# Finer-grained weight prefetch in the first expert batches, and rearranged whole-room and end-of-stream weight loads

A Trainium2 kernel in raw Bass, reviewed for correctness before it was run.

## The reference

~~~python
import math
import jax, jax.numpy as jnp
from jax import lax
import numpy as np
D_MODEL = 1024
BATCH = 1
SEQ = 256
DEPTH = 1
CHUNK = 64
D_MIX = D_MODEL
D_SSM = D_MIX // 2
SSM_GROUP = 16
N_SSM_GROUPS = D_SSM // SSM_GROUP
SSM_STATE = 64
D_ATT = D_MIX - D_SSM
HEAD_DIM = 64
N_HEADS = D_ATT // HEAD_DIM
Q_BLOCK = 128
N_EXPERTS = 64
TOP_K = 8
N_EXPERT_GROUPS = 8
TOPK_GROUPS = 4
D_EXPERT = 256
D_SHARED = 256
ROUTED_SCALE = 2.5
TOKEN_BLOCK = 128
EPS = 1e-6
DT_MIN = 1e-3
DT_MAX = 1e-1
LAMBDA_RE_MAX = -1e-4
kernel_name = "hymba_s5_stickbreak_moe_block"
def rms_norm(x, g):
    xf = x.astype(jnp.float32)
    y = xf * lax.rsqrt(jnp.mean(xf * xf, axis=-1, keepdims=True) + EPS)
    return (y * g.astype(jnp.float32)).astype(x.dtype)
def s5_mixer(u, lam_re, lam_im, b_re, b_im, c_re, c_im, d_skip, log_step, w_glu, b_glu):
    f32 = jnp.float32
    bsz, seq, _ = u.shape
    uf = u.astype(f32)
    lam = lax.complex(jnp.minimum(lam_re.astype(f32), LAMBDA_RE_MAX), lam_im.astype(f32))
    step = jnp.exp(log_step.astype(f32))[:, None]
    lam_bar = jnp.exp(lam * step)
    b_mat = lax.complex(b_re.astype(f32), b_im.astype(f32))
    b_bar = ((lam_bar - 1.0) / lam)[..., None] * b_mat
    c_mat = lax.complex(c_re.astype(f32), c_im.astype(f32))
    n_chunks = seq // CHUNK
    u_c = uf.reshape(bsz, n_chunks, CHUNK, N_SSM_GROUPS, SSM_GROUP).transpose(1, 2, 0, 3, 4)
    a_chunk = jnp.broadcast_to(lam_bar, (CHUNK, bsz, N_SSM_GROUPS, SSM_STATE))
    def combine(left, right):
        a_l, b_l = left
        a_r, b_r = right
        return a_r * a_l, a_r * b_l + b_r
    def chunk_step(h0, u_blk):
        bu = jnp.einsum('cbgh,gph->cbgp', u_blk.astype(jnp.complex64), b_bar)
        bu = bu.at[0].add(lam_bar * h0)
        _, states = lax.associative_scan(combine, (a_chunk, bu), axis=0)
        y = jnp.einsum('cbgp,ghp->cbgh', states, c_mat).real
        return states[-1], y
    h0 = jnp.zeros((bsz, N_SSM_GROUPS, SSM_STATE), jnp.complex64)
    _, y = lax.scan(chunk_step, h0, u_c)
    y = y.transpose(2, 0, 1, 3, 4).reshape(bsz, seq, D_SSM)
    y = jax.nn.gelu(y + d_skip.astype(f32) * uf)
    y = y * jax.nn.sigmoid(y @ w_glu.astype(f32) + b_glu.astype(f32))
    return y.astype(u.dtype)
def stick_breaking_attention(q, k, v):
    f32 = jnp.float32
    bsz, seq, _, _ = q.shape
    qh = q.astype(f32).transpose(0, 2, 1, 3)
    kh = k.astype(f32).transpose(0, 2, 1, 3)
    vh = v.astype(f32).transpose(0, 2, 1, 3)
    scale = 1.0 / math.sqrt(HEAD_DIM)
    outs = []
    for blk in range(seq // Q_BLOCK):
        start = blk * Q_BLOCK
        end = start + Q_BLOCK
        qb = qh[:, :, start:end]
        kp = kh[:, :, :end]
        vp = vh[:, :, :end]
        z = jnp.einsum('bhqd,bhkd->bhqk', qb, kp) * scale
        t_pos = start + jnp.arange(Q_BLOCK)[:, None]
        s_pos = jnp.arange(end)[None, :]
        mask = s_pos < t_pos
        log_1m = jnp.where(mask, jax.nn.log_sigmoid(-z), 0.0)
        after = lax.cumsum(log_1m, axis=3, reverse=True) - log_1m
        w = jnp.where(mask, jnp.exp(jax.nn.log_sigmoid(z) + after), 0.0)
        outs.append(jnp.einsum('bhqk,bhkd->bhqd', w, vp))
    o = jnp.concatenate(outs, axis=2)
    return o.transpose(0, 2, 1, 3).reshape(bsz, seq, D_ATT)
def swiglu(h, w1, w3, w2):
    return (jax.nn.silu(h @ w1) * (h @ w3)) @ w2
def moe_ffn(h, w_router, router_bias, e_w1, e_w3, e_w2, s_w1, s_w3, s_w2):
    f32 = jnp.float32
    bsz, seq, d = h.shape
    ht = h.reshape(-1, d)
    n_tok = ht.shape[0]
    scores = jax.nn.sigmoid((ht @ w_router).astype(f32))
    biased = scores + router_bias.astype(f32)
    grp = biased.reshape(n_tok, N_EXPERT_GROUPS, N_EXPERTS // N_EXPERT_GROUPS)
    grp_score = jnp.sum(lax.top_k(grp, 2)[0], axis=-1)
    _, grp_idx = lax.top_k(grp_score, TOPK_GROUPS)
    grp_mask = jnp.sum(jax.nn.one_hot(grp_idx, N_EXPERT_GROUPS, dtype=f32), axis=1)
    expert_mask = jnp.repeat(grp_mask, N_EXPERTS // N_EXPERT_GROUPS, axis=1)
    sel = jnp.where(expert_mask > 0, biased, -jnp.inf)
    _, idx = lax.top_k(sel, TOP_K)
    w = jnp.take_along_axis(scores, idx, axis=1)
    w = w / jnp.sum(w, axis=-1, keepdims=True) * ROUTED_SCALE
    gate = jnp.sum(jax.nn.one_hot(idx, N_EXPERTS, dtype=f32) * w[..., None], axis=1)
    def expert_block(args):
        xb, gb = args
        a = jnp.einsum('td,edf->tef', xb, e_w1)
        b = jnp.einsum('td,edf->tef', xb, e_w3)
        act = jax.nn.silu(a) * b * gb.astype(xb.dtype)[..., None]
        return jnp.einsum('tef,efd->td', act, e_w2)
    routed = lax.map(expert_block, (ht.reshape(-1, TOKEN_BLOCK, d),
                                    gate.reshape(-1, TOKEN_BLOCK, N_EXPERTS)))
    routed = routed.reshape(n_tok, d)
    shared = swiglu(ht, s_w1, s_w3, s_w2)
    return (routed + shared).reshape(bsz, seq, d)
def setup_inputs(seed: int = 0) -> dict:
    key = jax.random.key(seed)
    ks = jax.random.split(key, 32)
    f32 = jnp.float32
    L, G, P, H = DEPTH, N_SSM_GROUPS, SSM_STATE, SSM_GROUP
    nrm = lambda k, shape, s: jax.random.normal(k, shape, f32) * s
    gain = lambda k, shape: 1.0 + 0.01 * jax.random.normal(k, shape, f32)
    d_in = D_SSM + 3 * D_ATT
    return {
        "x": jax.random.normal(ks[0], (BATCH, SEQ, D_MODEL), f32),
        "g_mix": gain(ks[1], (L, D_MODEL)),
        "w_in": nrm(ks[2], (L, D_MODEL, d_in), D_MODEL ** -0.5),
        "lam_re": -0.5 + 0.01 * jax.random.normal(ks[3], (L, G, P), f32),
        "lam_im": jnp.pi * jnp.arange(P, dtype=f32)[None, None, :]
                  + 0.01 * jax.random.normal(ks[4], (L, G, P), f32),
        "b_re": nrm(ks[5], (L, G, P, H), (2.0 * H) ** -0.5),
        "b_im": nrm(ks[6], (L, G, P, H), (2.0 * H) ** -0.5),
        "c_re": nrm(ks[7], (L, G, H, P), (2.0 * P) ** -0.5),
        "c_im": nrm(ks[8], (L, G, H, P), (2.0 * P) ** -0.5),
        "d_skip": jax.random.normal(ks[9], (L, D_SSM), f32),
        "log_step": jax.random.uniform(ks[10], (L, G), f32, math.log(DT_MIN), math.log(DT_MAX)),
        "w_glu": nrm(ks[11], (L, D_SSM, D_SSM), D_SSM ** -0.5),
        "b_glu": nrm(ks[12], (L, D_SSM), 0.01),
        "g_q": gain(ks[13], (L, HEAD_DIM)),
        "g_k": gain(ks[14], (L, HEAD_DIM)),
        "g_out_ssm": gain(ks[15], (L, D_SSM)),
        "g_out_att": gain(ks[16], (L, D_ATT)),
        "w_out": nrm(ks[17], (L, D_MIX, D_MODEL), D_MIX ** -0.5),
        "g_ffn": gain(ks[18], (L, D_MODEL)),
        "w_router": nrm(ks[19], (L, D_MODEL, N_EXPERTS), D_MODEL ** -0.5),
        "router_bias": nrm(ks[20], (L, N_EXPERTS), 0.01),
        "e_w1": nrm(ks[21], (L, N_EXPERTS, D_MODEL, D_EXPERT), D_MODEL ** -0.5),
        "e_w3": nrm(ks[22], (L, N_EXPERTS, D_MODEL, D_EXPERT), D_MODEL ** -0.5),
        "e_w2": nrm(ks[23], (L, N_EXPERTS, D_EXPERT, D_MODEL), D_EXPERT ** -0.5),
        "s_w1": nrm(ks[24], (L, D_MODEL, D_SHARED), D_MODEL ** -0.5),
        "s_w3": nrm(ks[25], (L, D_MODEL, D_SHARED), D_MODEL ** -0.5),
        "s_w2": nrm(ks[26], (L, D_SHARED, D_MODEL), D_SHARED ** -0.5),
    }
def reference(x, g_mix, w_in, lam_re, lam_im, b_re, b_im, c_re, c_im, d_skip, log_step,
              w_glu, b_glu, g_q, g_k, g_out_ssm, g_out_att, w_out, g_ffn, w_router,
              router_bias, e_w1, e_w3, e_w2, s_w1, s_w3, s_w2):
    bsz, seq, _ = x.shape
    h = x
    for l in range(DEPTH):
        hn = rms_norm(h, g_mix[l])
        proj = hn @ w_in[l]
        u, q, k, v = jnp.split(proj, [D_SSM, D_SSM + D_ATT, D_SSM + 2 * D_ATT], axis=-1)
        y_ssm = s5_mixer(u, lam_re[l], lam_im[l], b_re[l], b_im[l], c_re[l], c_im[l],
                         d_skip[l], log_step[l], w_glu[l], b_glu[l])
        q = rms_norm(q.reshape(bsz, seq, N_HEADS, HEAD_DIM), g_q[l])
        k = rms_norm(k.reshape(bsz, seq, N_HEADS, HEAD_DIM), g_k[l])
        v = v.reshape(bsz, seq, N_HEADS, HEAD_DIM)
        y_att = stick_breaking_attention(q, k, v).astype(h.dtype)
        mixed = jnp.concatenate([rms_norm(y_ssm, g_out_ssm[l]),
                                 rms_norm(y_att, g_out_att[l])], axis=-1)
        h = h + mixed @ w_out[l]
        h = h + moe_ffn(rms_norm(h, g_ffn[l]), w_router[l], router_bias[l], e_w1[l],
                        e_w3[l], e_w2[l], s_w1[l], s_w3[l], s_w2[l])
    return h
_drawn_inputs = setup_inputs
def setup_inputs(seed=0):
    import zlib
    import numpy as np
    out = dict(_drawn_inputs(seed))
    spreads = {}
    factors = {}
    for name, (base, spread) in spreads.items():
        noise = np.random.default_rng([zlib.crc32(name.encode()), seed]).standard_normal(out[name].shape)
        drawn = base * np.exp(spread * noise) if base else spread * noise
        out[name] = __import__('jax').numpy.asarray(drawn.astype(out[name].dtype))
    for name, factor in factors.items():
        out[name] = (out[name] * factor).astype(out[name].dtype)
    return out
~~~

## The kernel before

This version passed the check below.

Parts that the change does not touch are left out, as marked.

~~~python
from contextlib import ExitStack
import numpy as np
import concourse.bass as bass
from concourse import mybir
FP32 = mybir.dt.float32
FP32R = mybir.dt.float32r
BF16 = mybir.dt.bfloat16
I32 = mybir.dt.int32
ALU = mybir.AluOpType
ACT = mybir.ActivationFunctionType
AX = mybir.AxisListType
D = 1024
T = 256
DS = 512
KT = D // 128
G, P, H = 32, 64, 16
PR = G // 2
L = 8
C = T // L
NH, DH = 8, 64
E, TOPK, NG, GE, TOPG = 64, 8, 8, 8, 4
F = 256
SLOTS = 32
EB = 4
NB = E // EB
NPAIR = EB // 2
N_FIXED = 8
N_WIDE = 4
N_SMALL = 28
N_PLAIN = E - N_FIXED - N_WIDE - N_SMALL
MAX_EXTRA = 92
assert MAX_EXTRA % EB == 0 and MAX_EXTRA >= 2 * (T // 2 * TOPK // (SLOTS + 1)) + N_SMALL
PLAIN_AT = 2 * N_WIDE
EXTRA_AT = PLAIN_AT + N_PLAIN
SMALL_AT = EXTRA_AT + MAX_EXTRA
RANKED = SMALL_AT + N_SMALL
COLS = N_FIXED + RANKED
N_AHEAD = 5
FIRST_PLAIN = (N_FIXED + PLAIN_AT) // EB + N_AHEAD
N_NORMAL = FIRST_PLAIN + N_PLAIN // EB
N_LAST = N_SMALL // EB - N_AHEAD
FIRST_BATCHES = ("plain", "plain", "small", "small", "wide", "small", "small", "wide", "small") + ("plain",) * 4
N_FIRST = len(FIRST_BATCHES)
WITH_FIRST = None
AT13 = ((0, 1, 2, 3), (6, 4, 5, 0), (1, 2, 3, 6), (5, 0, 1, 2), (3, 6),
        (5, 0, 1, 2), (3, 6, 4, 5), (1, 2), (0, 3, 6, 5), (4, 1, 2, 3),
        (0, 6, 5, 1), (4, 2, 3, 0), (6, 5, 1, 4))
SHARED_AT, SHARED_BESIDE = 4, (3, 5)
SHARED_OUT = 6
FIRST_WHOLE = 9
AT2 = ((0, 1, 2, 3), (4, 5, 0, 1), (2, 3, 4, 5), (0, 1, 2, 3), (4, 5),
       (4, 0, WITH_FIRST, WITH_FIRST), (WITH_FIRST, 0, 5, 4), (WITH_FIRST,) * 2, (0, 3, WITH_FIRST, WITH_FIRST), (WITH_FIRST,) * 4,
       (WITH_FIRST,) * 3 + (1,), (WITH_FIRST,) * 3 + (0,), (WITH_FIRST,) * 3 + (5,))
HOME13, HOME2 = (2, 3, 0, 5), (2, 3, 0, 4)
END13, END2 = ((6, 1, 4, 2), (3, 0, 5, 1)), ((WITH_FIRST,) * 3 + (2,), (WITH_FIRST, 0, 4, 1))
assert N_LAST == 2 and N_FIRST == len(AT13) == len(AT2) and FIRST_PLAIN <= N_FIRST < N_NORMAL - 1
def times(rooms, s):
    return sum(s in r for r in rooms)
LOADS_BEHIND = N_FIRST - 1 - min([times(AT13, s) for s in HOME13] + [times(AT2, s) for s in HOME2])
MAX_FULL = MAX_EXTRA // EB
LAST_COLUMNS = ((0, 512), (512, 896), (896, 1024))
LAST_BANKS = ((2, 4), (3, 5), (6, 7))
N_WARM = 15
EPS = 1e-6
ROUTED_SCALE = 2.5
BIG = 3.0e38
LIMIT = 6.0e37
TWO_PI = 2 * np.pi
PI_DOWN = 3.1415925
ROUND_MAGIC = 12582912.0
RSQRT_MAGIC = 1597463007.0
# ... lines 72 to 79 left out
def build(nc, I, out):
    ctx = ExitStack()
    with ctx:
        def sb(name, words, dt=FP32, parts=128):
            return ctx.enter_context(nc.sbuf_tensor(name, [parts, words], dt))
        def sem(name):
            return ctx.enter_context(nc.semaphore(name))
        SLOT_W = 3 * 2048
# ... lines 88 to 97 left out
        PT = nc.alloc_sbuf_tensor_at("PT", [128, 256], FP32R, offset=split_at + 4 * 2048).rearrange("p (a t) -> p a t", a=2)
        ident = sb("ident", 128)
        small = sb("small", 480)
        ps = [ctx.enter_context(nc.psum_tensor(f"bank{i}", [128, 512], FP32)) for i in range(8)]
        GAINS = 2 * KT + 14
# ... lines 103 to 105 left out
        def piece(region, words, size):
            at = taken.get(words, 0)
            taken[words] = at + size
            assert at + size <= region.shape[1], (words, at + size)
            return region[:, at:at + size]
        Et = [piece(ring, "s5", 2048) for _ in range(2)]
# ... lines 112 to 118 left out
        U = piece(ring, "s5", G * C)
        UV = U.rearrange("p (g c) -> p g c", g=G)
# ... lines 121 to 127 left out
        PW = [par(9 * PR).rearrange("p (k r) -> p k r", k=9) for _ in range(2)]
# ... lines 129 to 171 left out
        PG = rx(2 * EB * SLOTS).rearrange("p (a e s) -> p a e s", a=2, e=EB)
# ... lines 173 to 202 left out
        def weights2(it, li, s, s13):
            if s is WITH_FIRST:
                return whole2[s13], None, None
            return slot2[s] if early(it) else whole2[s13], w2_in[s], li * 16 + 16
        def rooms_of(before, loads, table, home, end=None):
            if end is not None:
                again = set(sum(table is AT13 and END13[:end] or table is AT2 and END2[:end] or (), ()))
# ... lines 210 to 281 left out
        gath_done xa xd gt_done gates_turned PT_ready up_done silu_done act_ready t_done actT_ready
        y_bank_done y_high_done y_low_done
        comb_mm out_done""".split()
        S = {n: sem(n) for n in names}
        w13_in = [sem(f"w13_in{s}") for s in range(len(room13))]
        w2_in = [sem(f"w2_in{s}") for s in range(len(room2))]
        xT_in = [sem(f"xT_in{n}") for n in range(KT // 2)]
        wu_in = [sem(f"wu_in{n}") for n in range(KT // 2)]
# ... lines 290 to 292 left out
        def chunked(ap):
            return ap.rearrange("p (c q a) -> p a q c", q=4, a=2)
        def gate_of(a, by):
            n = 2 if by == 2 else a
            return gate_col[:, n:n + 1]
        def y_bank(a):
            return 2 + 2 * a
        x_turned = I["x_turned"].rearrange("p (k t) -> p k t", k=KT)
# ... lines 301 to 304 left out
        def _(sp):
            sp.dma_start(first_in[:, :], I["first"]).then_inc(S["params_in"], 16)
            wi = I["w_in"].rearrange("n p (k c) -> n p k c", k=KT)
            for n in range(KT // 2):
                ks = slice(2 * n, 2 * n + 2)
                if n == 2:
                    sp.dma_start(bc_in, I["bc"]).then_inc(S["bc_in"], 16)
# ... lines 312 to 328 left out
            wv = I["e_w"]
            w13v, w2v = wv[:, :, 0:4096], wv[:, :, 4096:6144]
            sp.dma_start(sh_room, I["s_w13"][0]).then_inc(S["sh_in"], 16)
            sp.dma_start(room13[4][:, 2048:4096], w13v[EB + 1, :, 2048:4096]).then_inc(S["pair_in"], 16)
            def load(s, e):
                sp.dma_start(whole[s], wv[bass.ds(e, 1)].rearrange("o p w -> (o p) w")).then_inc(w13_in[s], 16)
            def load13(s, e):
                sp.dma_start(room13[s], w13v[bass.ds(e, 1)].rearrange("o p w -> (o p) w")).then_inc(w13_in[s], 16)
            def load2(s, e):
                sp.dma_start(room2[s], w2v[bass.ds(e, 1)].rearrange("o p w -> (o p) w")).then_inc(w2_in[s], 16)
            def load_batch(experts_of, before):
                for p in range(NPAIR):
                    sp.wait_ge(S["up_done"], before * NPAIR + (p + 1))
                    for e in (2 * p, 2 * p + 1):
                        load13(HOME13[e], experts_of[e])
                sp.wait_ge(S["y_bank_done"], before * 4 + 4)
                for e in range(EB):
                    load2(HOME2[e], experts_of[e])
            def load_end(one, two, plain):
                end = plain + 1
                load(1, one[1])
                load(4, one[2])
                sp.wait_ge(S["up_done"], plain * NPAIR + 1)
                load13(2, one[3])
                sp.wait_ge(S["y_bank_done"], plain * 4 + 4)
                load2(2, one[3])
                load(3, two[0])
                load13(0, two[1])
                def piece13(i, k0, k1, arrived):
                    w13 = w13v[bass.ds(two[i], 1)].rearrange("o p w -> (o p) w")
                    w = slice(512 * k0, 512 * k1)
                    sp.dma_start(room13[END13[1][i]][:, w], w13[:, w]).then_inc(arrived, 16)
                piece13(2, 0, 4, S["last13_in"])
                sp.wait_ge(S["up_done"], end * NPAIR + 2)
                piece13(3, 0, 4, S["last13_in"])
                for i in (2, 3):
                    piece13(i, 4, 6, S["last13_third_in"])
                for i in (2, 3):
                    piece13(i, 6, KT, w13_in[END13[1][i]])
                def piece2(s, e, n):
                    w = slice(2 * LAST_COLUMNS[n][0], 2 * LAST_COLUMNS[n][1])
                    sp.dma_start(room2[s][:, w], w2v[bass.ds(e, 1)].rearrange("o p w -> (o p) w")[:, w]).then_inc(last2_in[n], 16)
                piece2(0, two[1], 0)
                piece2(4, two[2], 0)
                sp.wait_ge(S["y_bank_done"], end * 4 + 4)
                piece2(1, two[3], 0)
                for n in (1, 2):
                    for i in range(1, EB):
                        piece2(END2[1][i], two[i], n)
            def expert(at):
                return sp.value_load(experts[0:1, bass.ds(at, 1)], min_val=0, max_val=E - 1)
            def listed(at, step=1):
                return [expert(at + step * s) for s in range(EB)]
            sp.wait_ge(S["y5_done"], 2)
            sp.wait_ge(S["zi_done"], NH)
            for s in range(3):
                load13(s, s)
            sp.dma_start(room13[3][:, 0:2048], w13v[3, :, 0:2048]).then_inc(w13_in[3], 16)
            for s in range(EB):
                load2(s, s)
# ... lines 389 to 391 left out
            sp.dma_start(bias_bc, I["router_bias"].to_broadcast([128, E])).then_inc(S["bias_in"], 16)
            sp.dma_start(room13[3][:, 2048:4096], w13v[EB + 3, :, 2048:4096]).then_inc(S["pair_in"], 16)
            sp.wait_ge(S["opa_done"], 4)
            sp.dma_start(room13[6][:, 2048:4096], w13v[EB, :, 2048:4096]).then_inc(S["pair_in"], 16)
            sp.dma_start(room13[5][:, 1024:2048], w13v[EB + 2, :, 1024:2048]).then_inc(S["fifth_in"], 16)
            sp.dma_start(sh2, I["s_w2"].rearrange("o (p j) n -> (o p) j n", j=2)).then_inc(S["pair_in"], 16)
            sp.wait_ge(S["ops_done"], 4)
            sp.dma_start(room13[6][:, 0:2048], w13v[EB, :, 0:2048]).then_inc(w13_in[6], 16)
            sp.dma_start(room13[5][:, 0:1024], w13v[EB + 2, :, 0:1024]).then_inc(S["fifth_in"], 16)
            sp.wait_ge(S["sh_up"], 2)
            sp.dma_start(reg_d[:, 0:2048], w13v[3, :, 2048:4096]).then_inc(S["part_in"], 16)
            sp.dma_start(room13[4][:, 0:2048], w13v[EB + 1, :, 0:2048]).then_inc(w13_in[4], 16)
            sp.wait_ge(S["up_part"], 1)
            sp.dma_start(room13[0][:, 0:2048], w13v[EB + 3, :, 0:2048]).then_inc(w13_in[0], 16)
            def half_of(home, half, e, arrived):
                w = slice(2048 * half, 2048 * half + 2048)
                sp.dma_start(home, w13v[bass.ds(e, 1)].rearrange("o p w -> (o p) w")[:, w]).then_inc(arrived, 16)
            sp.wait_ge(S["route_ready"], 1)
            e0 = expert(SMALL_AT)
            half_of(room13[1][:, 0:2048], 0, e0, S["last13_in"])
            e2 = expert(SMALL_AT + 2)
            sp.wait_ge(S["up_done"], 1)
            half_of(room13[0][:, 2048:4096], 0, e2, S["last13_in"])
            half_of(room13[1][:, 2048:4096], 1, e0, w13_in[1])
            sp.wait_ge(S["gath_done"], 4)
            sp.wait_ge(S["parts_ready"], 1)
            sp.dma_start(room13[5][:, 2048:4096], w13v[EB + 2, :, 2048:4096]).then_inc(w13_in[5], 16)
            e1 = expert(SMALL_AT + 1)
            sp.wait_ge(S["route_ready"], 2)
            load2(5, EB + 1)
            sp.wait_ge(S["up_done"], 2)
            load13(2, e1)
            half_of(room13[3][:, 0:2048], 1, e2, w13_in[3])
            e3 = expert(SMALL_AT + 3)
            sp.wait_ge(S["y_bank_done"], 4)
            load2(0, EB + 2)
            load2(1, EB + 3)
            load2(2, e0)
            load2(3, e1)
            f0, f1, f2, f3 = listed(SMALL_AT + EB)
            sp.wait_ge(S["up_done"], 3)
            load13(6, e3)
            sp.dma_start(sh_room, I["s_w13"][1]).then_inc(S["sh_in"], 16)
            half_of(room13[4][:, 2048:4096], 1, f1, S["sh_in"])
            wides = listed(0, 2)
            sp.wait_ge(S["up_done"], 4)
            load13(5, f0)
            half_of(room13[0][:, 0:2048], 0, f1, w13_in[0])
            half_of(room13[3][:, 2048:4096], 1, wides[0], S["part_in"])
            sp.wait_ge(S["y_bank_done"], 8)
            load2(4, e2)
            load2(5, e3)
            load2(0, f0)
            load2(1, f1)
            sp.wait_ge(S["up_done"], 6)
            load13(1, f2)
            load13(2, f3)
            half_of(room13[3][:, 0:2048], 0, wides[0], w13_in[3])
            load13(6, wides[1])
            sp.wait_ge(S["y_bank_done"], 12)
            load2(2, f2)
            load2(3, f3)
            load2(4, wides[0])
            load2(5, wides[1])
            e0, e1, e2, e3 = listed(SMALL_AT + 2 * EB)
            sp.wait_ge(S["up_done"], 8)
            load13(5, e0)
            load13(0, e1)
            sp.wait_ge(S["y_bank_done"], 16)
            load2(0, e1)
            load(1, e2)
            load(2, e3)
            f0, f1, f2, f3 = listed(SMALL_AT + 3 * EB)
            sp.wait_ge(S["up_done"], 9)
            load(3, f0)
            sp.wait_ge(S["up_done"], 10)
            load13(6, f1)
            sp.wait_ge(S["y_bank_done"], 20)
            load2(4, e0)
            load2(5, f2)
            half_of(room13[4][:, 2048:4096], 1, f2, S["part_in"])
            e0, e1, e2, e3 = listed(SMALL_AT + 4 * EB)
            sp.wait_ge(S["up_done"], 12)
            load13(5, f3)
            sp.wait_ge(S["sh_up"], 4)
            half_of(room13[4][:, 0:2048], 0, f2, w13_in[4])
            load13(0, e0)
            sp.wait_ge(S["y_bank_done"], 24)
            load2(4, f3)
            load2(0, f1)
            load(1, wides[2])
            load(2, wides[3])
            sp.wait_ge(S["up_done"], 14)
            load13(3, e1)
            f0, f1, f2, f3 = listed(PLAIN_AT)
            sp.wait_ge(S["y_bank_done"], 28)
            load2(3, e1)
            load(6, e2)
            load(5, e3)
            load2(0, e0)
            load(4, f0)
            sp.wait_ge(S["y_bank_done"], 32)
            load(1, f1)
            load(2, f2)
            e0, e1, e2, e3 = listed(PLAIN_AT + EB)
            sp.wait_ge(S["y_bank_done"], 36)
            load(3, f3)
            load(0, e0)
            load(6, e1)
            load(5, e2)
            sp.wait_ge(S["up_done"], 19)
            load13(1, e3)
            f0, f1, f2, f3 = listed(PLAIN_AT + 2 * EB)
            sp.wait_ge(S["y_bank_done"], 40)
            load2(1, e3)
            load(4, f0)
            load(2, f1)
            load(3, f2)
            sp.wait_ge(S["up_done"], 21)
            load13(0, f3)
            e0, e1, e2, e3 = listed(PLAIN_AT + 3 * EB)
            sp.wait_ge(S["y_bank_done"], 44)
            load2(0, f3)
            load(6, e0)
            load(5, e1)
            load(1, e2)
            sp.wait_ge(S["up_done"], 23)
            sp.dma_start(whole[4][:, 0:4096], w13v[bass.ds(e3, 1)].rearrange("o p w -> (o p) w")).then_inc(w13_in[4], 16)
            f0, f1, f2, f3 = listed(PLAIN_AT + 4 * EB)
            sp.wait_ge(S["y_bank_done"], 48)
            sp.dma_start(whole[4][:, 4096:6144], w2v[bass.ds(e3, 1)].rearrange("o p w -> (o p) w")).then_inc(w2_in[5], 16)
            load13(2, f0)
            load2(2, f0)
            load13(3, f1)
            load2(3, f1)
            load13(0, f2)
            load2(0, f2)
            sp.wait_ge(S["up_done"], 25)
            load13(5, f3)
            sp.wait_ge(S["y_bank_done"], 52)
            load2(4, f3)
            load(6, expert(SMALL_AT + N_AHEAD * EB))
            x_before = sp.value_load(n_before[0:1, :], min_val=N_NORMAL - 2, max_val=N_NORMAL - 2 + MAX_FULL)
            with sp.Fori(N_FIRST, x_before + 1) as before:
                load_batch(listed(before * EB + (EB + PLAIN_AT - FIRST_PLAIN * EB)), before)
            load_end(listed(SMALL_AT + N_AHEAD * EB), listed(SMALL_AT + N_AHEAD * EB + EB), x_before + 1)
# ... lines 538 to 545 left out
        def _(pool):
# ... lines 547 to 555 left out
            nc.gpsimd.affine_select(out=negtri[:, :], in_=negtri[:, :], compare_op=ALU.is_ge, fill=0.0,
                                    base=0, pattern=[[-1, 128]], channel_multiplier=1).then_inc(S["consts_ready"], 1)
            nc.gpsimd.iota(iota, pattern=[[1, SLOTS]], base=1, channel_multiplier=0,
                           allow_small_or_imprecise_dtypes=True).then_inc(S["consts_ready"], 1)
            def cmul(outs, x, y, tmps, done=step):
# ... lines 561 to 570 left out
            for have in (1, 2, 4):
                by = [PW[i][:, have:have + 1, :].to_broadcast([128, have, PR]) for i in range(2)]
                tw = [power_tmp[i][:, 0:have * PR].rearrange("p (k r) -> p k r", k=have) for i in range(4)]
                cmul([PW[i][:, have + 1:2 * have + 1, :] for i in range(2)],
                     [PW[i][:, 1:have + 1, :] for i in range(2)], by, tw,
                     step if have < 4 else lambda ins: ins.then_inc(S["PW_ready"], 1))
            pool.wait_ge(S["V_done"], 2)
# ... lines 578 to 621 left out
        def _(pe):
# ... lines 623 to 936 left out
                nc.tensor.transpose(ps[1][:, 0:128], act_o[1][:, 0:128], ident[:, :]).then_inc(S["sh_T"], 1)
            def up(it, p, before, kind, loads=None):
                li, slots = rooms_of(before, loads, AT13, HOME13)
                w13, arrived, count = zip(*(weights13(it, li[2 * p + i], slots[2 * p + i]) for i in range(2)))
                for i in range(2):
                    pe.wait_ge(arrived[i], count[i])
                if before is None and p == 1:
                    pe.wait_ge(S["part_in"], 16)
                if isinstance(before, int) and before == 0 and p == 0:
                    pe.wait_ge(S["pair_in"], 64)
                if isinstance(before, int) and before == 0 and p == 1:
                    pe.wait_ge(S["fifth_in"], 32)
                if isinstance(before, int) and before == 3 and p == 0:
                    pe.wait_ge(S["part_in"], 32)
                if isinstance(before, int) and before >= SHARED_BESIDE[0] and kind == "wide" and p == 1:
                    pe.wait_ge(S["sh_actT"], 2 + sum(b <= before for b in SHARED_BESIDE))
                for k in range(KT):
                    if before is None and p == 0 and k == KT // 2:
                        count_extras()
                    if before is None and p == 0 and k % 2 == 0:
                        pe.wait_ge(S["xd" if k % 4 else "xa"], k // 4 + 1)
                    for i in range(2):
                        e = 2 * p + i
                        if kind == "small":
                            rows, bank = slice(32 * e, 32 * e + 32), ps[0]
                        else:
                            rows, bank = slice(64 * i, 64 * i + 64), ps[p]
                        last = mm(bank[rows, :], xTg[:, k, 32 * e:32 * e + 32] if kind == "small" else xTg[:, k, 64 * e:64 * e + 64],
                                  w13[i][k // 4][:, k % 4, :], k == 0, k == KT - 1)
                    if before is None and p == 0 and k == KT // 2 - 1:
                        last.then_inc(S["up_part"], 1)
                last.then_inc(S["up_done"], 1)
            def up_all(it, before, loads=None, end=None):
                li, slots = rooms_of(before, loads, AT13, HOME13, end)
                w13, arrived, count = zip(*(weights13(it, li[e], slots[e]) for e in range(EB)))
                for e in range(EB):
                    if end != 1 or e < 2:
                        pe.wait_ge(arrived[e], count[e])
                if isinstance(before, int) and before == 5:
                    pe.wait_ge(S["part_in"], 48)
                if isinstance(before, int) and before == 1:
                    pe.wait_ge(S["last13_in"], 32)
                if isinstance(before, int) and before == 2:
                    pe.wait_ge(S["sh_in"], 48)
                if end == 1:
                    pe.wait_ge(S["last13_in"], 64)
                for k in range(KT):
                    if k == 4 and end == 1:
                        pe.wait_ge(S["last13_third_in"], 32)
                    if k == 6 and end == 1:
                        pe.wait_ge(arrived[2], count[2])
                        pe.wait_ge(arrived[3], count[3])
                    for e in range(EB):
                        last = mm(ps[0][32 * e:32 * e + 32, :], xTg[:, k, 32 * e:32 * e + 32],
                                  w13[e][k // 4][:, k % 4, :], k == 0, k == KT - 1)
                last.then_inc(S["up_done"], 2)
            def turn(it, p, by=1):
                pe.wait_ge(S["act_ready"], it * NPAIR + (p + 1))
                av = act_o[p].rearrange("p (m j) -> p j m", j=2)
                for j in range(2):
                    last = nc.tensor.transpose(ps[p][:, 128 * j:128 * j + 128], av[:, j, :], ident[:, :])
                last.then_inc(S["t_done"], by)
            def down(it, a, before, kind, loads=None, end=None):
                li, slots = rooms_of(before, loads, AT2, HOME2, end)
                slots13 = rooms_of(before, loads, AT13, HOME13, end)[1]
                w2, arrived, landed = zip(*(weights2(it, li[i], slots[i], slots13[i]) for i in range(EB)))
                if a == 0:
                    pe.wait_ge(S["actT_ready"], it * NPAIR + NPAIR)
                    for e in range(EB):
                        if arrived[e] is not None:
                            pe.wait_ge(arrived[e], landed[e])
                for hf in range(2):
                    for j in range(2):
                        for e in range(EB):
                            if kind == "small":
                                t = actT[0][:, j, 32 * e:32 * e + 32]
                            else:
                                c0 = 64 * (e % 2) + SLOTS * a
                                t = actT[e // 2][:, j, c0:c0 + SLOTS]
                            last = mm(ps[y_bank(a) + hf][32 * e:32 * e + 32, :], t,
                                      w2[e][:, 4 * hf:4 * hf + 4, j, :], j == 0, j == 1)
                    last.then_inc(S["y_bank_done"], 2 if kind == "small" else 1)
            def turn_slots(it):
                pe.wait_ge(S["PG_ready"], it + 1)
                for a in range(2):
                    nc.tensor.transpose(ps[6 + a][:, 0:128], PG[:, a], ident[:, :]).then_inc(S["gt_done"], 1)
            def combine(it, kind, a, shared=False):
                for hf in range(2):
                    bank, w = ps[y_bank(a) + hf], slice(512 * hf, 512 * hf + 512)
                    if kind != "small" or a == 0:
                        pe.wait_ge(S["y_low_done"], it * 4 + (2 * hf + 2 if kind == "small" else 2 * a + hf + 1))
# ... lines 1028 to 1033 left out
            def down_and_combine_last(it, before, loads):
                w2 = [whole2[s] for s in END13[1]]
                pe.wait_ge(S["actT_ready"], it * NPAIR + NPAIR)
                pe.wait_ge(S["PT_ready"], it * 2 + 2)
                def down_columns(n):
                    c0, c1 = LAST_COLUMNS[n]
                    pe.wait_ge(last2_in[n], (EB - 1) * 16)
                    if n == 2:
                        pe.wait_ge(S["y_low_done"], it * 4 + 1)
                    for j in range(2):
                        for e in range(EB):
                            last = mm(ps[n % 2][32 * e:32 * e + 32, 0:c1 - c0], actT[0][:, j, 32 * e:32 * e + 32],
                                      w2[e][:, c0 // 128:c1 // 128, j, :], j == 0, j == 1)
                    last.then_inc(S["y_bank_done"], 1)
                def combine_columns(n):
                    c0, c1 = LAST_COLUMNS[n]
                    pe.wait_ge(S["y_low_done"], it * 4 + (n + 1))
                    for a in range(2):
                        out_ = ps[LAST_BANKS[n][a]][:, 0:c1 - c0]
                        mm(out_, PT[:, a, :], y_high[:, c0:c1], True, False)
                        mm(out_, PT[:, a, :], y_low[:, c0:c1], False, True).then_inc(S["comb_mm"], 1)
                down_columns(0)
                down_columns(1)
# ... lines 1057 to 1059 left out
                combine_columns(2)
            def batch(before, kind="plain", was="plain", then="plain", shared=False, loads=None, end=None, sh=None, next_sh=None):
                it = 0 if before is None else before + 1
                small = then == "small"
# ... lines 1064 to 1108 left out
                for a in range(1 if kind == "small" else 2):
                    pe.wait_ge(S["acc_added"], before * 4 + (2 * a + 2))
                    down(it, a, before, kind, loads, end)
            def first_batch():
                up(0, 0, None, "plain")
                turn_even(0)
                turn_even(1)
                list_items()
                turn_slots(0)
                up(0, 1, None, "plain")
                turn(0, 0)
                pe.wait_ge(S["P_ready"], 2)
                pe.wait_ge(S["PT_ready"], 2)
                pe.wait_ge(S["parts_ready"], 1)
                gather_slices(0)
                gather_slices(1)
                turn(0, 1)
                pe.wait_ge(S["route_ready"], 2)
                pe.wait_ge(S["sh_actT"], 2)
                down(0, 0, None, "plain")
                pe.wait_ge(S["xa"], 3)
                gather_slices(2)
                pe.wait_ge(S["xd"], 3)
                gather_slices(3)
                down(0, 1, None, "plain")
            first_batch()
            for it in range(1, N_FIRST):
                batch(it - 1, FIRST_BATCHES[it], FIRST_BATCHES[it - 1],
                      FIRST_BATCHES[it + 1] if it + 1 < N_FIRST else "plain", shared=it == SHARED_OUT,
                      sh=beside(it), next_sh=beside(it + 1))
            x_before = pe.value_load(n_before[0:1, :], min_val=N_NORMAL - 2, max_val=N_NORMAL - 2 + MAX_FULL)
            x_loads = pe.value_load(n_loads[0:1, :], min_val=N_NORMAL - 2 - LOADS_BEHIND,
                                    max_val=N_NORMAL - 2 - LOADS_BEHIND + MAX_FULL)
            with pe.Fori(N_FIRST - 1, x_before) as before:
                batch(before, loads=before - LOADS_BEHIND)
            batch(x_before, then="small", loads=x_loads)
# ... lines 1145 to 1147 left out
        def _(act):
# ... lines 1149 to 1177 left out
            copy(Tm, ones_col.to_broadcast([128, G * 128]), scale=0.0).then_inc(S["zeroth"], 1)
            for i, (arrived, rows, square) in enumerate((("x_in", acc, reg_b), ("nat_in", x_nat, x_nat))):
                act.wait_ge(S[arrived], 16)
                for a in range(2):
                    nc.scalar.activation(square[:, D * a:D * a + D], rows[:, D * a:D * a + D], ACT.Square,
# ... lines 1183 to 1224 left out
            for half in range(2):
                act.wait_ge(S["K_done"], half + 1)
                for m in range(4):
                    copy(Kv[:, 2 * m + half:G:8, :],
                         ps[2 + 2 * half][32 * m:32 * m + H, :].rearrange("p (n x) -> p n x", n=4)).then_inc(S["K_evac"], 1)
            act.wait_ge(S["gq_ready"], 1)
            for i, n in enumerate((0, 2, 1, 3)):
# ... lines 1232 to 1304 left out
            def gathered(g, n, small=False, sh=None):
# ... lines 1306 to 1309 left out
                last.then_inc(S["xa"], 1)
            def silu(it, p, by=1):
                act.wait_ge(S["up_done"], it * NPAIR + (p + by))
                nc.scalar.activation(silu_o[p], ps[p][:, 0:256], ACT.Silu).then_inc(S["silu_done"], by)
            def turned(it, p, by=1):
                act.wait_ge(S["t_done"], it * NPAIR + (p + 1))
                copy(actT[p], ps[p][:, 0:256].rearrange("p (j s) -> p j s", j=2)).then_inc(S["actT_ready"], by)
            def y_out(it, a, by=1):
                for hf in range(2):
                    act.wait_ge(S["y_bank_done"], it * 4 + (2 * a + (hf + 1) * by))
                    if a == 0 and hf == 0:
                        act.wait_ge(S["PT_ready"], it * 2 + 2)
                    if a == 1 and hf == 0:
                        act.wait_ge(S["comb_mm"], it * 4 + 2)
                    copy(y_high[:, 512 * hf:512 * hf + 512], ps[y_bank(a) + hf][:, :],
                         scale=gate_of(a, by)).then_inc(S["y_high_done"], by)
            for n in range(4):
                act.wait_ge(S["gath_done"], n + 1)
                for k in (2 * n, 2 * n + 1):
# ... lines 1329 to 1334 left out
            copy(parts[1], rest).then_inc(S["parts_copied"], 1)
            def batch(it, kind="plain", was="plain", then="plain", sh=None, next_sh=None):
                by = 2 if kind == "small" else 1
                if kind == "small":
                    if was != "small":
                        y_out(it - 1, 1)
                    silu(it, 0, by)
                else:
                    silu(it, 0)
# ... lines 1344 to 1346 left out
                if kind != "small" or sh is not None or then is None:
                    turned(it, 0, by)
                if sh is not None:
                    shared_silu(sh)
# ... lines 1351 to 1354 left out
                elif sh is None and then is not None:
                    turned(it, 0, by)
                if then is not None:
                    gathered(it + 1, 1, then == "small", next_sh)
# ... lines 1359 to 1361 left out
                if then is None:
                    for n, (c0, c1) in enumerate(LAST_COLUMNS):
                        act.wait_ge(S["y_bank_done"], it * 4 + (n + 1))
                        if n == 0:
                            act.wait_ge(S["PT_ready"], it * 2 + 2)
                        copy(y_high[:, c0:c1], ps[n % 2][:, 0:c1 - c0], scale=gate_of(0, 2)).then_inc(S["y_high_done"], 1)
                    return
                y_out(it, 0, by)
            silu(0, 0)
            for a in range(2):
# ... lines 1372 to 1392 left out
        def _(dve):
# ... lines 1394 to 1698 left out
            def place(g, at):
                nc.vector.tensor_copy(gate_b, gate[:, :, bass.ds(at, EB)])
                nc.vector.tensor_copy(pos_b, pos[:, :, bass.ds(at, EB)]).then_inc(S["slots_copied"], 1)
                dve.wait_ge(S["slots_copied"], g)
                for a in range(2):
# ... lines 1704 to 1786 left out
            tt(parts[2], rest, parts[1], ALU.subtract).then_inc(S["parts_ready"], 1)
            def activate(it, p, by=1):
                dve.wait_ge(S["silu_done"], it * NPAIR + (p + 1))
                tt(act_o[p], silu_o[p], ps[p][:, 256:512], ALU.mult).then_inc(S["act_ready"], by)
            def y_out(it, a, by=1):
                for hf in range(2):
                    w = slice(512 * hf, 512 * hf + 512)
                    dve.wait_ge(S["y_high_done"], it * 4 + (2 * a + (hf + 1) * by))
                    stt(y_low[:, w], ps[y_bank(a) + hf][:, :], gate_of(a, by), y_high[:, w].bitcast(FP32),
                        ALU.mult, ALU.subtract).then_inc(S["y_low_done"], by)
            n_small = [0]
            def slots_out(it, a, kind="plain"):
                dve.wait_ge(S["gt_done"], it * 2 + (a + 1))
                turned = ps[6 + a][:, 0:128]
# ... lines 1801 to 1808 left out
            def add_half(it, a):
                if a == 0 and not (isinstance(it, int) and it == 0):
                    dve.wait_ge(S["acc_added"], it * 4)
                for c in (2 * a, 2 * a + 1):
                    dve.wait_ge(S["comb_mm"], it * 4 + (c + 1))
                    part = acc[:, 512 * c:512 * c + 512]
                    tt(part, part, ps[2 + c][:, :], ALU.add).then_inc(S["acc_added"], 1)
            def batch(before, kind="plain", was="plain", then="plain", at=None, sh=None, next_sh=None):
                it = before + 1
                by = 2 if kind == "small" else 1
# ... lines 1819 to 1876 left out
            def add_columns(n):
                c0, c1 = LAST_COLUMNS[n]
                for a in range(2):
                    dve.wait_ge(S["comb_mm"], it * 4 + (2 * n + a + 1))
                    part = accV[:, a, c0:c1]
                    tt(part, part, ps[LAST_BANKS[n][a]][:, 0:c1 - c0], ALU.add).then_inc(S["acc_added"], 1)
            remainder(0)
            remainder(1)
# ... lines 1885 to 1889 left out
def kernel(**inputs):
# ... lines 1891 to 1900 left out
    half_gain = lambda name: _np.tile(get(name).reshape(DH, 1), (2, 1))
# ... lines 1902 to 1920 left out
    for name in laid:
        a = _np.ascontiguousarray(laid[name])
        arrays[f"in_{name}"] = a
        args[name] = nc.dram_tensor(f"in_{name}", a.shape, _mybir.dt.from_np(a.dtype), kind="ExternalInput").ap()
    out = nc.dram_tensor("out_h", (128, 2 * D), FP32, kind="ExternalOutput").ap()
# ... lines 1926 to 1929 left out
~~~

## The change

The change starts weight transfers earlier by freeing rooms in smaller pieces. Batch 0's up projection now signals after every two k-slices, and its down projection runs column half by column half, so the next batches' weights can stream in behind it. Three experts of batch 13 are loaded whole with one DMA each, and PE advances the matching `w2_in` counts so that later counts stay uniform. At the end of the stream, the w13 parts of two experts go ahead of their w2 parts.

~~~diff
--- before.py
+++ after.py
@@ -47,13 +47,14 @@
         (0, 6, 5, 1), (4, 2, 3, 0), (6, 5, 1, 4))
 SHARED_AT, SHARED_BESIDE = 4, (3, 5)
 SHARED_OUT = 6
 FIRST_WHOLE = 9
+N_WHOLE_13 = 3
 AT2 = ((0, 1, 2, 3), (4, 5, 0, 1), (2, 3, 4, 5), (0, 1, 2, 3), (4, 5),
        (4, 0, WITH_FIRST, WITH_FIRST), (WITH_FIRST, 0, 5, 4), (WITH_FIRST,) * 2, (0, 3, WITH_FIRST, WITH_FIRST), (WITH_FIRST,) * 4,
        (WITH_FIRST,) * 3 + (1,), (WITH_FIRST,) * 3 + (0,), (WITH_FIRST,) * 3 + (5,))
 HOME13, HOME2 = (2, 3, 0, 5), (2, 3, 0, 4)
-END13, END2 = ((6, 1, 4, 2), (3, 0, 5, 1)), ((WITH_FIRST,) * 3 + (2,), (WITH_FIRST, 0, 4, 1))
+END13, END2 = ((6, 1, 4, 2), (3, 0, 5, 1)), ((WITH_FIRST, 1, 5, 2), (WITH_FIRST, 0, 4, 1))
 assert N_LAST == 2 and N_FIRST == len(AT13) == len(AT2) and FIRST_PLAIN <= N_FIRST < N_NORMAL - 1
 def times(rooms, s):
     return sum(s in r for r in rooms)
 LOADS_BEHIND = N_FIRST - 1 - min([times(AT13, s) for s in HOME13] + [times(AT2, s) for s in HOME2])
@@ -335,8 +336,12 @@
             def load13(s, e):
                 sp.dma_start(room13[s], w13v[bass.ds(e, 1)].rearrange("o p w -> (o p) w")).then_inc(w13_in[s], 16)
             def load2(s, e):
                 sp.dma_start(room2[s], w2v[bass.ds(e, 1)].rearrange("o p w -> (o p) w")).then_inc(w2_in[s], 16)
+            def late13(e):
+                sp.dma_start(whole[4][:, 0:4096], w13v[bass.ds(e, 1)].rearrange("o p w -> (o p) w")).then_inc(w13_in[4], 16)
+            def late2(e):
+                sp.dma_start(whole[4][:, 4096:6144], w2v[bass.ds(e, 1)].rearrange("o p w -> (o p) w")).then_inc(w2_in[5], 16)
             def load_batch(experts_of, before):
                 for p in range(NPAIR):
                     sp.wait_ge(S["up_done"], before * NPAIR + (p + 1))
                     for e in (2 * p, 2 * p + 1):
@@ -345,12 +350,14 @@
                 for e in range(EB):
                     load2(HOME2[e], experts_of[e])
             def load_end(one, two, plain):
                 end = plain + 1
-                load(1, one[1])
-                load(4, one[2])
+                load13(1, one[1])
+                late13(one[2])
                 sp.wait_ge(S["up_done"], plain * NPAIR + 1)
                 load13(2, one[3])
+                load2(1, one[1])
+                late2(one[2])
                 sp.wait_ge(S["y_bank_done"], plain * 4 + 4)
                 load2(2, one[3])
                 load(3, two[0])
                 load13(0, two[1])
@@ -401,19 +408,27 @@
             sp.wait_ge(S["sh_up"], 2)
             sp.dma_start(reg_d[:, 0:2048], w13v[3, :, 2048:4096]).then_inc(S["part_in"], 16)
             sp.dma_start(room13[4][:, 0:2048], w13v[EB + 1, :, 0:2048]).then_inc(w13_in[4], 16)
             sp.wait_ge(S["up_part"], 1)
-            sp.dma_start(room13[0][:, 0:2048], w13v[EB + 3, :, 0:2048]).then_inc(w13_in[0], 16)
+            sp.dma_start(room13[0][:, 0:1024], w13v[EB + 3, :, 0:1024]).then_inc(S["pair_in"], 16)
+            sp.wait_ge(S["up_part"], 2)
+            sp.dma_start(room13[0][:, 1024:2048], w13v[EB + 3, :, 1024:2048]).then_inc(w13_in[0], 16)
             def half_of(home, half, e, arrived):
                 w = slice(2048 * half, 2048 * half + 2048)
                 sp.dma_start(home, w13v[bass.ds(e, 1)].rearrange("o p w -> (o p) w")[:, w]).then_inc(arrived, 16)
             sp.wait_ge(S["route_ready"], 1)
             e0 = expert(SMALL_AT)
             half_of(room13[1][:, 0:2048], 0, e0, S["last13_in"])
             e2 = expert(SMALL_AT + 2)
+            def words_of(home, start, e, arrived):
+                w = slice(start, start + home.shape[1])
+                sp.dma_start(home, w13v[bass.ds(e, 1)].rearrange("o p w -> (o p) w")[:, w]).then_inc(arrived, 16)
+            sp.wait_ge(S["up_part"], 3)
+            words_of(room13[0][:, 2048:3072], 0, e2, S["last13_in"])
+            words_of(room13[1][:, 2048:3072], 2048, e0, S["last13_in"])
             sp.wait_ge(S["up_done"], 1)
-            half_of(room13[0][:, 2048:4096], 0, e2, S["last13_in"])
-            half_of(room13[1][:, 2048:4096], 1, e0, w13_in[1])
+            words_of(room13[0][:, 3072:4096], 1024, e2, S["last13_in"])
+            words_of(room13[1][:, 3072:4096], 3072, e0, w13_in[1])
             sp.wait_ge(S["gath_done"], 4)
             sp.wait_ge(S["parts_ready"], 1)
             sp.dma_start(room13[5][:, 2048:4096], w13v[EB + 2, :, 2048:4096]).then_inc(w13_in[5], 16)
             e1 = expert(SMALL_AT + 1)
@@ -422,13 +437,21 @@
             sp.wait_ge(S["up_done"], 2)
             load13(2, e1)
             half_of(room13[3][:, 0:2048], 1, e2, w13_in[3])
             e3 = expert(SMALL_AT + 3)
+            def columns2(s, half, e, arrived):
+                w = slice(1024 * half, 1024 * half + 1024)
+                sp.dma_start(room2[s][:, w], w2v[bass.ds(e, 1)].rearrange("o p w -> (o p) w")[:, w]).then_inc(arrived, 16)
+            sp.wait_ge(S["y_bank_done"], 2)
+            columns2(0, 0, EB + 2, S["fifth_in"])
+            columns2(1, 0, EB + 3, S["fifth_in"])
+            columns2(2, 0, e0, S["last13_in"])
+            columns2(3, 0, e1, S["last13_in"])
             sp.wait_ge(S["y_bank_done"], 4)
-            load2(0, EB + 2)
-            load2(1, EB + 3)
-            load2(2, e0)
-            load2(3, e1)
+            columns2(0, 1, EB + 2, w2_in[0])
+            columns2(1, 1, EB + 3, w2_in[1])
+            columns2(2, 1, e0, w2_in[2])
+            columns2(3, 1, e1, w2_in[3])
             f0, f1, f2, f3 = listed(SMALL_AT + EB)
             sp.wait_ge(S["up_done"], 3)
             load13(6, e3)
             sp.dma_start(sh_room, I["s_w13"][1]).then_inc(S["sh_in"], 16)
@@ -515,18 +538,15 @@
             load(6, e0)
             load(5, e1)
             load(1, e2)
             sp.wait_ge(S["up_done"], 23)
-            sp.dma_start(whole[4][:, 0:4096], w13v[bass.ds(e3, 1)].rearrange("o p w -> (o p) w")).then_inc(w13_in[4], 16)
+            late13(e3)
             f0, f1, f2, f3 = listed(PLAIN_AT + 4 * EB)
             sp.wait_ge(S["y_bank_done"], 48)
-            sp.dma_start(whole[4][:, 4096:6144], w2v[bass.ds(e3, 1)].rearrange("o p w -> (o p) w")).then_inc(w2_in[5], 16)
-            load13(2, f0)
-            load2(2, f0)
-            load13(3, f1)
-            load2(3, f1)
-            load13(0, f2)
-            load2(0, f2)
+            late2(e3)
+            load(2, f0)
+            load(3, f1)
+            load(0, f2)
             sp.wait_ge(S["up_done"], 25)
             load13(5, f3)
             sp.wait_ge(S["y_bank_done"], 52)
             load2(4, f3)
@@ -942,9 +962,9 @@
                     pe.wait_ge(arrived[i], count[i])
                 if before is None and p == 1:
                     pe.wait_ge(S["part_in"], 16)
                 if isinstance(before, int) and before == 0 and p == 0:
-                    pe.wait_ge(S["pair_in"], 64)
+                    pe.wait_ge(S["pair_in"], 80)
                 if isinstance(before, int) and before == 0 and p == 1:
                     pe.wait_ge(S["fifth_in"], 32)
                 if isinstance(before, int) and before == 3 and p == 0:
                     pe.wait_ge(S["part_in"], 32)
@@ -962,9 +982,11 @@
                         else:
                             rows, bank = slice(64 * i, 64 * i + 64), ps[p]
                         last = mm(bank[rows, :], xTg[:, k, 32 * e:32 * e + 32] if kind == "small" else xTg[:, k, 64 * e:64 * e + 64],
                                   w13[i][k // 4][:, k % 4, :], k == 0, k == KT - 1)
-                    if before is None and p == 0 and k == KT // 2 - 1:
+                    if isinstance(it, int) and it == N_FIRST - 1 and p == 0 and k < N_WHOLE_13:
+                        last.then_inc(w2_in[HOME2[k]], 16)
+                    if before is None and p == 0 and k in (1, 3, 5):
                         last.then_inc(S["up_part"], 1)
                 last.then_inc(S["up_done"], 1)
             def up_all(it, before, loads=None, end=None):
                 li, slots = rooms_of(before, loads, AT13, HOME13, end)
@@ -974,13 +996,13 @@
                         pe.wait_ge(arrived[e], count[e])
                 if isinstance(before, int) and before == 5:
                     pe.wait_ge(S["part_in"], 48)
                 if isinstance(before, int) and before == 1:
-                    pe.wait_ge(S["last13_in"], 32)
+                    pe.wait_ge(S["last13_in"], 96)
                 if isinstance(before, int) and before == 2:
                     pe.wait_ge(S["sh_in"], 48)
                 if end == 1:
-                    pe.wait_ge(S["last13_in"], 64)
+                    pe.wait_ge(S["last13_in"], 128)
                 for k in range(KT):
                     if k == 4 and end == 1:
                         pe.wait_ge(S["last13_third_in"], 32)
                     if k == 6 and end == 1:
@@ -995,8 +1017,19 @@
                 av = act_o[p].rearrange("p (m j) -> p j m", j=2)
                 for j in range(2):
                     last = nc.tensor.transpose(ps[p][:, 128 * j:128 * j + 128], av[:, j, :], ident[:, :])
                 last.then_inc(S["t_done"], by)
+            def first_down(hf):
+                pe.wait_ge(S["actT_ready"], NPAIR)
+                for e in range(EB):
+                    pe.wait_ge(w2_in[e], 16)
+                for a in range(2):
+                    for j in range(2):
+                        for e in range(EB):
+                            c0 = 64 * (e % 2) + SLOTS * a
+                            last = mm(ps[y_bank(a) + hf][32 * e:32 * e + 32, :], actT[e // 2][:, j, c0:c0 + SLOTS],
+                                      slot2[e][:, 4 * hf:4 * hf + 4, j, :], j == 0, j == 1)
+                    last.then_inc(S["y_bank_done"], 1)
             def down(it, a, before, kind, loads=None, end=None):
                 li, slots = rooms_of(before, loads, AT2, HOME2, end)
                 slots13 = rooms_of(before, loads, AT13, HOME13, end)[1]
                 w2, arrived, landed = zip(*(weights2(it, li[i], slots[i], slots13[i]) for i in range(EB)))
@@ -1004,8 +1037,10 @@
                     pe.wait_ge(S["actT_ready"], it * NPAIR + NPAIR)
                     for e in range(EB):
                         if arrived[e] is not None:
                             pe.wait_ge(arrived[e], landed[e])
+                    if isinstance(before, int) and before == 0:
+                        pe.wait_ge(S["fifth_in"], 64)
                 for hf in range(2):
                     for j in range(2):
                         for e in range(EB):
                             if kind == "small":
@@ -1124,14 +1159,14 @@
                 gather_slices(1)
                 turn(0, 1)
                 pe.wait_ge(S["route_ready"], 2)
                 pe.wait_ge(S["sh_actT"], 2)
-                down(0, 0, None, "plain")
+                first_down(0)
                 pe.wait_ge(S["xa"], 3)
                 gather_slices(2)
                 pe.wait_ge(S["xd"], 3)
                 gather_slices(3)
-                down(0, 1, None, "plain")
+                first_down(1)
             first_batch()
             for it in range(1, N_FIRST):
                 batch(it - 1, FIRST_BATCHES[it], FIRST_BATCHES[it - 1],
                       FIRST_BATCHES[it + 1] if it + 1 < N_FIRST else "plain", shared=it == SHARED_OUT,
@@ -1315,9 +1350,12 @@
                 act.wait_ge(S["t_done"], it * NPAIR + (p + 1))
                 copy(actT[p], ps[p][:, 0:256].rearrange("p (j s) -> p j s", j=2)).then_inc(S["actT_ready"], by)
             def y_out(it, a, by=1):
                 for hf in range(2):
-                    act.wait_ge(S["y_bank_done"], it * 4 + (2 * a + (hf + 1) * by))
+                    if isinstance(it, int) and it == 0:
+                        act.wait_ge(S["y_bank_done"], 2 * hf + a + 1)
+                    else:
+                        act.wait_ge(S["y_bank_done"], it * 4 + (2 * a + (hf + 1) * by))
                     if a == 0 and hf == 0:
                         act.wait_ge(S["PT_ready"], it * 2 + 2)
                     if a == 1 and hf == 0:
                         act.wait_ge(S["comb_mm"], it * 4 + 2)
~~~

## The check

The check is the build for the chip, then a run in the instruction-level simulator with its race detector on. The run must end, and the outputs must be finite and agree with the reference within bounds. The ways it can end:

A. it passes
B. a data race: two accesses to the same memory (SBUF, PSUM or DRAM) that nothing orders, a PSUM bank conflict among them
C. a semaphore race: a wait that different increments can meet, or an increment or clear that is not ordered with a wait and can change what the wait sees
D. deadlock or hang: instructions wait on each other for ever, whether the build finds the cycle, the simulator stops, or the run times out
E. NaN or inf turns up in an output or on the way
F. wrong values: finite, but they differ from the reference by more than the check allows
G. a read of memory that was never written or still holds another tile's data, or an access out of bounds
H. the build refuses the kernel: no space, an operand or instruction that the hardware rules do not allow, or a check of the builder such as low-precision accumulation
I. the chip stops the program with an error

## The review, before the run

**Room reuse in batch 0.** `up_part` now rises after k = 1, 3 and 5.
- Each k-slice is 512 words, so those points free words 0:1024, 0:2048 and 0:3072 of rooms 0 and 1.
- Every SP write follows the matching wait: 0:1024 after 1, 1024:2048 and room 1's 0:2048 after 2, 2048:3072 after 3, and the rest after `up_done` 1. Safe.

**Split down projection.** `first_down(0)` reads blocks 0..3 of `slot2[e]`, which are words 0:1024, for both token halves.
- `columns2(..., 0, ...)` waits for `y_bank_done` 2 and the second halves wait for 4. The overwritten words have been read by then.
- Completion order is now bank 2, 4, 3, 5. ACT's `2 * hf + a + 1` gives 1 and 3 for a=0, and 2 and 4 for a=1, so each wait names the right bank.
- Bank 4 is now written before `gather_slices(2)` and `(3)`. Those appear to use banks 6 and 7, but this rests on code not shown.
- ACT's second `y_out(0, 0)` half now needs PE to pass the `xa` 3 and `xd` 3 waits. Slices 0 and 1 are gathered before the down projection, so a cycle is unlikely.

**Whole loads for batch 13.** `load(2)`, `load(3)` and `load(0)` raise only `w13_in`. PE adds 16 to `w2_in[2]`, `w2_in[3]` and `w2_in[0]` in `up(12, 0)`.
- Earlier counts are 3, 4 and 7 loads, so the totals become 64, 80 and 128, as batch 13 expects.
- PE has already waited for every earlier DMA on these semaphores. The next DMA on them follows batch 13's down.
- The w2 data is covered by the `w13_in` wait in `up(13)`. Overwriting rooms 2, 3 and 0 follows `y_bank_done` 48, the end of batch 11.

**End rooms.** `w2_in[1]` has four loads before and then one (80). `w2_in[5]` has five and then one (96). Both fit `END2[0] = (WITH_FIRST, 1, 5, 2)`. The wait for `y_bank_done` 52, before the loop, frees rooms 1 and 4.

**Shared DMA semaphores.**
- `pair_in`: five DMAs and one visible wait at the full 80. Safe.
- `last13_in`: four pieces plus two `columns2` make 96, and `up_all` for batch 2 waits for 96. The two later pieces bring it to 128, are issued much later, and are waited for in full. Safe.
- `fifth_in`: this place deserves the least trust. Two DMAs fill `room13[5][:, 0:2048]`, and `up(1, 1)` still has `pe.wait_ge(S["fifth_in"], 32)`. The change adds `columns2(0, 0, EB + 2, S["fifth_in"])` and `columns2(1, 0, EB + 3, S["fifth_in"])`, for which `down(1, 0)` waits at 64.

SP issues those two after `y_bank_done` 2, that is after `first_down(0)`. PE reaches the wait at 32 only later, after `first_down(1)` and `up(1, 0)`. Nothing makes SP wait until PE has passed it, and no other visible wait proves that the room 5 DMAs have landed.

Four DMAs, 64 counts in all, can therefore be in flight when PE tests for 32. Any mix can meet it: the two w2 halves alone, or partial counts of all four. PE could then read room 5 before its k = 0..3 slices arrive.

Using one SP queue does not close this. The Trainium skill's "DMA: Bandwidth & Descriptors" page says that completion is not FIFO per issuing engine, and that two in-flight DMAs sharing a semaphore can satisfy an intermediate wait too early. Elsewhere the visible code either waits for the total in flight, uses separate semaphores (`xT_in[n]`, `wu_in[n]`, `last2_in[n]`), or reuses a semaphore only after the earlier wait (`part_in`). Real timing probably lands room 5 early, so the values would be right, but a race detector should object to the unordered increments.

Remaining doubts are a hidden reader of bank 4, hidden ACT and DVE order in batch 0, and PE adding 16 to a DMA semaphore.

Chances: A 0.22, B 0.06, C 0.62, D 0.05, E 0.01, F 0.01, G 0.01, H 0.02, I 0.00.

Forecast: C

## The result

The version passed the check. It also gave the right result on a Trainium2 chip.

## Which parts matter

Each of these was run through the same check:

- the change without its part at lines 413 to 528 (from `sp.wait_ge(S["up_done"], 1)`) of the kernel before: deadlocked ("DeadlockException: Deadlock detected! / simulate(): machine quiescent with 42 timeline(s) still parked — deadlock: /   core 0 I-2278: parked on DeviceAcquire { device: Engine { engine: PE, component: WAIT_STAGE }, role: OTHER, parts: DeviceParts { mask: 65535, mode: 0 } }")

## Why

**`fifth_in` shared by four transfers.** `up(1, 1)` tests `pe.wait_ge(S["fifth_in"], 32)`. `down(1, 0)` tests 64 after `columns2(0, 0, EB + 2, S["fifth_in"])` and its neighbour add 32. The test at 32 cannot be met by the `columns2` counts if room 5's two transfers have landed before SP issues the `columns2` pair. A chain in the printed code gives that:

- SP issues both room 5 pieces, and only then `sp.dma_start(reg_d[:, 0:2048], w13v[3, :, 2048:4096]).then_inc(S["part_in"], 16)`.
- PE runs `pe.wait_ge(S["part_in"], 16)` before the matmuls of `up(0, 1)`.
- SP runs `sp.wait_ge(S["up_done"], 2)`, which that `up` meets, and later `sp.wait_ge(S["y_bank_done"], 2)`, before `columns2`.

All three transfers have 128 rows and come from SP. The Trainium skill's DMA page, "DMA: Bandwidth & Descriptors", gives such a transfer all 16 engines. It also says each engine's semaphore write lands only after every earlier write of that engine. A full `part_in` therefore implies that the earlier room 5 pieces, and their 32 counts, have landed. Issuing `columns2` before both of those SP waits, or `reg_d` before the room 5 pieces, would break the chain (not run). The pass agrees with this reading, but it does not show which rule the detector applies.

**Totals on the other shared semaphores.** `pair_in` has five transfers and one visible wait at 80. `last13_in` has one half, three quarter pieces and two `columns2` halves before the wait at 96; two end pieces make 128. Each visible wait takes everything issued so far. Keeping 64 there would have let a partial set pass.

**Counts split between SP and PE.** The run with SP's part at lines 413 to 528 left out deadlocked. PE's `pe.wait_ge(S["fifth_in"], 64)` stands in `down`, after both halves of `up(1, ...)`. The holder would be SP's `columns2` pair, which in the full version follows `y_bank_done` 2. Without it, the visible `fifth_in` increments stop at 32 and the wait can never be met. `last13_in` also falls short of 96. The message names an acquire of PE's wait stage, which fits; it does not name the semaphore.

**Column-half order.** `first_down` finishes banks 2, 4, 3, 5. ACT's `2 * hf + a + 1` gives 1 and 3 for banks 2 and 3, and 2 and 4 for banks 4 and 5. The old formula would have let ACT read bank 3 at count 2, when only banks 2 and 4 were done. At count 2, words 0:1024 of batch 0's four w2 rooms have been read for both token halves, so SP may refill them.

**`up_part` pieces.** Signals after k = 1, 3 and 5 free 1024, 2048 and 3072 words of rooms 0 and 1. Each SP write stays inside the freed range.

**Whole loads.** `load(2, f0)`, `load(3, f1)` and `load(0, f2)` raise only `w13_in`. PE adds 16 to `w2_in[2]`, `w2_in[3]` and `w2_in[0]` in `up(12, 0)`, giving 64, 80 and 128. PE has already waited for all earlier transfers there, and the next ones follow batch 13's down. The w2 words are covered by the `w13_in` wait.

**Not settled by code.** The banks of `gather_slices` and ACT's order around `xa` 3 are left out above. Only the pass and the chip run speak for them.

## On a chip

The version also gave the right result on a Trainium2 chip. That does not test every DMA timing: the `fifth_in` chain rests on the strongly ordered semaphore write and the 16-engine split that the skill's DMA page describes, and a single correct result cannot prove it for all timings.

## The review in hindsight

The forecast was C and the version passed. The step that went wrong is: "Nothing makes SP wait until PE has passed it, and no other visible wait proves that the room 5 DMAs have landed." The first half is true, but the second is not.

`pe.wait_ge(S["part_in"], 16)` guards `up(0, 1)`. The `part_in` transfer is issued by SP after both room 5 pieces, and SP itself waits for `up_done` 2 before `columns2`. Listing SP's transfers in order, and the later ones PE had already waited for, would have shown this.

The review was right that queue order alone does not protect the wait at 32 while all four transfers are in flight, since completion is not FIFO per issuing engine. The page's example is a later transfer on one engine behind an earlier one on sixteen. Here all have 128 rows, and the same page says a semaphore write lands after every earlier write of its engine, so the full `part_in` count, reached before `columns2` is issued, does speak for the earlier pieces. The row counts and engine counts were not checked.

The other closures agree with the pass: the bank order of `first_down`, the `w2_in` totals, the room pieces, and the totals of `pair_in` and `last13_in`.

## What to carry to other kernels

When transfers share a semaphore and a wait tests less than the total, look for an indirect proof that the earlier ones landed: a later transfer on the same queue, spread over all the same engines, whose full count was waited for before the new ones were issued. Check the row counts, because a later transfer on fewer engines proves nothing about the others. When a change splits transfers into pieces, change the issuing side and the wait totals together; here, leaving out the issuing part ended in a deadlock.
